# A change to a kernel

A Trainium2 kernel in raw Bass. Each change is traced through the code before it is run; then its result is given, and at the end why.

## The inputs

From the reference program:

~~~python
D_MODEL = 1024
BATCH = 1
SEQ = 512
DEPTH = 1
MIX_WIDTH = 512
RG_BLOCKS = 8
RG_BLOCK = MIX_WIDTH // RG_BLOCKS
RG_C = 8.0
CONV_WIDTH = 4
SB_HEADS = 8
SB_HEAD_DIM = MIX_WIDTH // SB_HEADS
Q_BLOCK = 128
HG_HEADS = 4
HG_KEY_DIM = MIX_WIDTH // HG_HEADS
HG_VAL_DIM = MIX_WIDTH // HG_HEADS
HG_CHUNK = 64
D_FF = 4 * D_MODEL
N_BRANCH = 3
N_NORMS = 4
EPS = 1e-6
LB_FLOOR = 1e-30
IN_WIDTHS = (MIX_WIDTH,) * 8 + (D_MODEL,) * 3
D_IN = 8 * MIX_WIDTH + 3 * D_MODEL
kernel_name = "hybrid_rglru_stickbreak_hgrn2_trunk"
_drawn_inputs = setup_inputs
def setup_inputs(seed: int = 0) -> dict:
    key = jax.random.key(seed)
    ks = jax.random.split(key, 20)
    f32 = jnp.float32
    nrm = lambda k, s: jax.random.normal(k, s, f32)
    x = nrm(ks[0], (BATCH, SEQ, D_MODEL))
    ln_gains = 1.0 + 0.02 * nrm(ks[1], (DEPTH, N_NORMS, D_MODEL))
    w_in = nrm(ks[2], (DEPTH, D_MODEL, D_IN)) * D_MODEL ** -0.5
    conv_w = nrm(ks[3], (DEPTH, CONV_WIDTH, MIX_WIDTH)) * CONV_WIDTH ** -0.5
    conv_b = 0.01 * nrm(ks[4], (DEPTH, MIX_WIDTH))
    rg_w_a = nrm(ks[5], (DEPTH, RG_BLOCKS, RG_BLOCK, RG_BLOCK)) * RG_BLOCK ** -0.5
    rg_b_a = 0.01 * nrm(ks[6], (DEPTH, MIX_WIDTH))
    rg_w_x = nrm(ks[7], (DEPTH, RG_BLOCKS, RG_BLOCK, RG_BLOCK)) * RG_BLOCK ** -0.5
    rg_b_x = 0.01 * nrm(ks[8], (DEPTH, MIX_WIDTH))
    u = jax.random.uniform(ks[9], (DEPTH, MIX_WIDTH), f32, minval=0.9, maxval=0.999)
    p = u ** (1.0 / RG_C)
    rg_lambda = jnp.log(p) - jnp.log1p(-p)
    lb_logits = 0.1 * nrm(ks[10], (DEPTH, MIX_WIDTH))
    hgrn_norm = 1.0 + 0.02 * nrm(ks[11], (DEPTH, HG_VAL_DIM))
    w_branch = nrm(ks[12], (DEPTH, N_BRANCH, MIX_WIDTH, D_MODEL)) * MIX_WIDTH ** -0.5
    w_out = nrm(ks[13], (DEPTH, D_MODEL, D_MODEL)) * D_MODEL ** -0.5
    w_up = nrm(ks[14], (DEPTH, D_MODEL, D_FF)) * D_MODEL ** -0.5
    w_down = nrm(ks[15], (DEPTH, D_FF, D_MODEL)) * D_FF ** -0.5
    return {"x": x, "ln_gains": ln_gains, "w_in": w_in, "conv_w": conv_w, "conv_b": conv_b,
            "rg_w_a": rg_w_a, "rg_b_a": rg_b_a, "rg_w_x": rg_w_x, "rg_b_x": rg_b_x,
            "rg_lambda": rg_lambda, "lb_logits": lb_logits, "hgrn_norm": hgrn_norm,
            "w_branch": w_branch, "w_out": w_out, "w_up": w_up, "w_down": w_down}
def setup_inputs(seed=0):
    import zlib
    import numpy as np
    out = dict(_drawn_inputs(seed))
    spreads = {}
    factors = {}
    for name, (base, spread) in spreads.items():
        noise = np.random.default_rng([zlib.crc32(name.encode()), seed]).standard_normal(out[name].shape)
        drawn = base * np.exp(spread * noise) if base else spread * noise
        out[name] = __import__('jax').numpy.asarray(drawn.astype(out[name].dtype))
    for name, factor in factors.items():
        out[name] = (out[name] * factor).astype(out[name].dtype)
    return out
~~~

## The kernel

This version passes the check below. Parts that the changes do not touch are left out, as marked.

~~~python
from contextlib import ExitStack
import concourse.bass as bass
from concourse import mybir
F32 = mybir.dt.float32
F32R = mybir.dt.float32r
I8 = mybir.dt.int8
ALU = mybir.AluOpType
ACT = mybir.ActivationFunctionType
P = 128
RAW = 4
MRAW = 4
RING = 8
EPS = 1e-6
LB_FLOOR = 1e-30
RG_C = 8.0
EXP_SET = "exp_and_others"
EXP_LN_SET = "natural_log_exp_and_others"
SIGMOID_SET = "sigmoid_and_others"
SILU_SET = "silu_and_others"
SQRT_SET = "sqrt_and_others"
GROUPS = [
    ("tok", 6),
# ... lines 23 to 31 left out
]
G_I, G_RG, G_Q, G_F, G_SQ, G_SK, G_SV = range(7)
G_GA = (7, 9)
G_GB = (11, 12)
G_G = 13
G_GC = (16, 17)
G_OUT = (20, 21)
RG_AT = 4 * G_RG
NS = 4 * len(GROUPS)
UNITS = [2 if kind == "br" else 4 for kind, _ in GROUPS]
FIRST_UNIT = [sum(UNITS[:g]) for g in range(len(GROUPS) + 1)]
NU = FIRST_UNIT[-1]
OWNER = [g for g, n in enumerate(UNITS) for _ in range(n)]
BY_ACT = {G_I, G_SQ, G_SK, G_SV, *G_OUT}
HG_AT = [16 + 4 * h for h in range(4)]
HG_OUT = [21, 25, 29, 34]
ATT_Z = (33, 36, 38, 40, 43, 45, 47, 49)
ATT_S = (36, 38, 40, 43, 45, 47, 49, 51)
ON_AT = 54
YC_AT = 64
LEVELS = (32, 16, 8, 4, 2, 1)
def split_slots():
    at = [[] for _ in range(NS)]
    for g in range(1, len(GROUPS)):
        after_branch = UNITS[g] == 4 and UNITS[g - 1] == 2
        before = UNITS[g] == 2 and UNITS[g + 1] == 4 if g + 1 < len(GROUPS) else False
        for u in range(UNITS[g]):
            if after_branch:
                slot = 4 * (g - 2) + 2 + u if u < 2 else 4 * (g - 1) + u - 2
            else:
                slot = 4 * (g - 1) + (u if before else u * 4 // UNITS[g])
            at[slot].append(FIRST_UNIT[g] + u)
    for u in range(4):
        at[NS - 4 + u].append(NU + u)
    return at
def trunk(nc, x, ln_gains, w_in, conv_w, conv_b, rg_w_a, rg_b_a, rg_w_x, rg_b_x,
          rg_lambda, lb_logits, hgrn_norm, w_branch, w_out, w_up, w_down, out):
    _, S, D = x.shape
    W = conv_b.shape[1]
    FF = w_up.shape[2]
    assert (S, D, W, FF) == (512, 1024, 512, 4096)
    NF = FF // 1024
    SPLIT_AT = split_slots()
# ... lines 75 to 81 left out
    def unit_source(U):
        g = OWNER[U]
        u = U - FIRST_UNIT[g]
        kind, what = GROUPS[g]
        if kind == "br":
            return wbr_v[what[0], what[1], u]
        return wout_v[what, u] if kind == "out" else win_v[what, u]
    with ExitStack() as ctx:
        def sb(name, shape, dt=F32):
            return ctx.enter_context(nc.sbuf_tensor(name, shape, dt))
        def sem(name):
            return ctx.enter_context(nc.semaphore(name))
        whi = sb("whi", [P, RING, 2, 512], F32R)
        wlo = sb("wlo", [P, RING, 2, 512], F32R)
        hhi = sb("hhi", [P, 8, 512], F32R)
        hlo = sb("hlo", [P, 8, 512], F32R)
        yhi = sb("yhi", [P, 8, 512], F32R)
        ylo = sb("ylo", [P, 8, 512], F32R)
        raw = sb("raw", [P, RAW, 2, 512])
        arena = sb("arena", [P, 18944])
        def at(col, *dims):
            n = 1
            for d in dims:
                n *= d
            ap = arena[:, col:col + n]
            if len(dims) == 2:
                ap = ap.rearrange("p (a b) -> p a b", b=dims[1])
            return ap
        XPW = 515
        rg_xp = at(0, 4, XPW)
        rg_xc = at(14336, 4, 512)
        rg_m = at(8192, 4, 512)
# ... lines 114 to 120 left out
        hg_v = at(6144, 4, 512)
# ... lines 122 to 131 left out
        stick = [at(12288, 1280), at(13568, 1280)]
        merged = [at(512 * j, 512) for j in range(4)] + [at(14848 + 512 * j, 512) for j in range(4)]
        gates = [at(2048, 4, 512), at(4096, 4, 512), at(4096, 4, 512), at(2048, 4, 512),
                 at(4096, 4, 512), at(8192, 4, 512)]
        hg_g = at(10240, 4, 512)
        br_t = [at(12288, 512), at(13056, 512)]
        hg_sq = at(12800, 128)
        hgain = at(12928, 128)
        xin = at(0, 4, 1024)
        xn = [at(8192, 1024), at(9216, 1024)]
        xsq = at(10240, 1024)
        gain0 = at(11264, 1024)[0:1]
        par_rows = at(12288, 128)
        ones_row = at(12544, P)[0:1]
# ... lines 146 to 158 left out
        scan_keep = sb("scan_keep", [P, 512])
        NPAR = 36
# ... lines 161 to 168 left out
        ss_half, ms_half = chan[:, 32:36], chan[:, 36:40]
        rstd = sb("rstd", [P, 4])
        hg_ss = sb("hg_ss", [P, 16])
        hg_rstd = sb("hg_rstd", [P, 16])
        dec = sb("dec", [P, 8])
        epsb = sb("epsb", [P, 1])
        pmain = ctx.enter_context(nc.psum_tensor("pmain", [P, 2, 512], F32))
        pside = ctx.enter_context(nc.psum_tensor("pside", [P, 6, 512], F32))
        pz = pside[:, 0:3, :].rearrange("p a n -> p (a n)")
        pyb = pside[:, 3, :]
        ph = [pside[:, 4, :], pside[:, 5, :]]
        raw_in = [sem(f"raw_in{i}") for i in range(RAW)]
        mraw_in = [sem(f"mraw_in{i}") for i in range(MRAW)]
# ... lines 182 to 193 left out
        const_ready = sem("const_ready")
# ... lines 195 to 204 left out
        rg_mult2, rg_mult, rg_out, ya_hi, ya_lo = (
            sem(n) for n in ("rg_mult2", "rg_mult", "rg_out", "ya_hi", "ya_lo"))
        q_sig, f_ln, f_abs, f_lse, f_k, b_ready = (
            sem(n) for n in ("q_sig", "f_ln", "f_abs", "f_lse", "f_k", "b_ready"))
# ... lines 209 to 211 left out
        on_a, on_d, g_ready, oc_ready, oc_t, yc_hi, yc_lo = (
            sem(n) for n in ("on_a", "on_d", "g_ready", "oc_ready", "oc_t", "yc_hi", "yc_lo"))
        z_done, sp_ln, sp_ready, sp_masked, suf_done, w_exp, w_ready, av_done, yb_hi, yb_lo = (
            sem(n) for n in ("z_done", "sp_ln", "sp_ready", "sp_masked", "suf_done", "w_exp", "w_ready",
                             "av_done", "yb_hi", "yb_lo"))
        gate_ready, merged_sum, merged_hi, merged_lo = (
            sem(n) for n in ("gate_ready", "merged_sum", "merged_hi", "merged_lo"))
        relu_done, hid_done, hid_hi, hid_lo = (sem(n) for n in ("relu_done", "hid_done", "hid_hi", "hid_lo"))
        sum_zero, y_done = sem("sum_zero"), sem("y_done")
        block = ctx.enter_context(nc.Block())
        def free_count(s):
            mine = (s // 4) in BY_ACT
            n = sum(1 for r in range(s + 1) if ((r // 4) in BY_ACT) == mine)
            return (act_free if mine else dve_free), n
        LAST = "last round"
        def rnd(f):
            return NF - 1 if f is LAST else f
        def mlp_tile(f, k):
            if type(f) is int and f == 0 and k in (2, 3):
                return pside[:, 4 + k - 2, :]
            return pmain[:, (NS + k) % 2]
        DVE_FREE0 = sum(1 for r in range(NS) if (r // 4) not in BY_ACT)
        def hi_of(t):
            return t.bitcast(F32)
        def halves(buf, m):
            v = buf.rearrange("p (b two m) -> p b two m", two=2, m=m)
            return v[:, :, 0, :], v[:, :, 1, :]
        @block.sync
        def _(sp):
            def load_unit(U):
                if U >= RAW:
                    sp.wait_ge(w_lo, U - RAW + 1)
                sp.dma_start(raw[:, U % RAW], unit_source(U)).then_inc(raw_in[U % RAW], 16)
            def load_x(t):
                sp.dma_start(xin[:, t], x_v[t]).then_inc(x_in[t], 16)
            load_x(0)
            sp.dma_start(gain0, ln_gains[0, 0:1, :]).then_inc(gain0_in, 16)
            load_unit(0)
            load_x(1)
# ... lines 251 to 254 left out
            load_x(3)
            sp.dma_start(par_rows[0:16], conv_w[0].rearrange("k (c p) -> (k c) p", p=P)).then_inc(par_in, 16)
            for i, v in enumerate((conv_b, rg_b_a, rg_b_x, rg_lambda, lb_logits)):
                sp.dma_start(par_rows[16 + 4 * i:20 + 4 * i],
                             v[0].rearrange("(c p) -> c p", p=P)).then_inc(par_in, 16)
            sp.wait_ge(rgw_zero, 1)
            for w, dst in ((rg_w_a, rg_wa), (rg_w_x, rg_wx)):
                for half in range(2):
                    src = w[0].rearrange("(j two) c d -> two c j d", two=2)[half]
                    sp.dma_start(dst[64 * half:64 * half + 64, :, 64 * half:64 * half + 64],
                                 src).then_inc(rgw_in, 16)
            for U in range(RAW, NU):
                if U == FIRST_UNIT[G_GB[1] + 2]:
                    sp.wait_ge(av_done, 8)
                    sp.dma_start(hgain, hgrn_norm[0:1, :].partition_broadcast(P)).then_inc(hgain_in, 16)
                load_unit(U)
            sp.wait_ge(merged_lo, 8)
            for t in range(4):
                sp.dma_start(x1[:, t], x_v[t]).then_inc(x_again, 16)
            for i, g in ((1, gain1), (2, gain2), (3, gain3)):
                sp.dma_start(g, ln_gains[0, i:i + 1, :].partition_broadcast(P)).then_inc(gains_in, 16)
            with sp.Fori(0, NF) as f:
                for g in range(4):
                    for u in range(4):
                        n = 4 * g + u
                        sp.wait_ge(w_lo, 16 * f + (NU + n - MRAW + 1))
                        src = wup_v[f, g, u] if g < 2 else wdn_v[f, g - 2, u]
                        sp.dma_start(mraw[:, n % MRAW], src).then_inc(mraw_in[n % MRAW], 16)
            for t in range(4):
                for half in range(2):
                    c = slice(512 * half, 512 * half + 512)
                    sp.wait_ge(y_done, 2 * t + half + 1)
                    sp.dma_start(out_v[t][:, c], o4[:, t, c]).then_inc(out_sent, 16)
            sp.wait_ge(out_sent, 128)
        @block.gpsimd
        def _(pool):
            count = [0]
            def step(ins):
                count[0] += 1
                ins.then_inc(pool_step, 1)
                pool.wait_ge(pool_step, count[0])
# ... lines 296 to 299 left out
            step(g.affine_select(out=ident[:], in_=ident[:], compare_op=ALU.not_equal, fill=1.0, base=0,
                                 pattern=[[-1, P]], channel_multiplier=1))
            g.memset(nones[:], -1.0).then_inc(const_ready, 1)
            step(g.memset(ntri[:], -1.0))
            step(g.affine_select(out=ntri[:], in_=ntri[:], compare_op=ALU.is_ge, fill=0.0, base=0,
                                 pattern=[[-1, P]], channel_multiplier=1))
            step(g.memset(scan_keep[:], 1.0))
            g.memset(scan_keep[:].rearrange("p (c n) -> p c n", n=64)[:, :, 0:1], 0.0).then_inc(const_ready, 1)
            g.memset(lev_k[1], 0.0)
            g.memset(rg_wa, 0.0)
            g.memset(rg_wx, 0.0).then_inc(rgw_zero, 1)
            step(g.memset(masks[:], 0))
            for l, m in enumerate(LEVELS):
# ... lines 313 to 319 left out
                if l < len(LEVELS) - 1:
                    step(last)
            last.then_inc(const_ready, 1)
            def level_k(h, p):
                if h == 0 and p == 0:
                    pool.wait_ge(f_k, 1)
                if h == 0 and p == 1:
                    pool.wait_ge(f_k, 4)
                    pool.wait_ge(b_ready, 4)
                for i in range(2):
                    r = 2 * p + i
                    if r == 0:
                        continue
                    pool.wait_ge(lev_e, 7 * h + r)
                    if r >= 3:
                        pool.wait_ge(lev_p, 7 * h + r - 1)
                    elif h:
                        pool.wait_ge(lev_p, 7 * h)
                        pool.wait_ge(kd_t, h)
                    if r == 7:
                        g.tensor_tensor(lev_k[i], hg_k[:, h], lev_q[i], ALU.mult).then_inc(lev_ke, 1)
                    else:
                        first = [halves(b, LEVELS[r - 1])[0] for b in (lev_k[i], hg_k[:, h], lev_q[i])]
                        g.tensor_tensor(*first, ALU.mult).then_inc(lev_ke, 1)
            def causal(buf, done):
                diag = buf[:, 0:1152].rearrange("p (b n) -> p b n", n=128)[:, 0:9:4, :]
                g.affine_select(out=diag, in_=diag, compare_op=ALU.is_gt, fill=0.0, base=0,
                                pattern=[[0, 3], [1, P]], channel_multiplier=-1)
                g.affine_select(out=buf[:, 896:1024], in_=buf[:, 896:1024], compare_op=ALU.is_gt, fill=0.0,
                                base=0, pattern=[[1, P]], channel_multiplier=-1).then_inc(done, 1)
            for s in range(NS):
                kind, what = GROUPS[s // 4]
                if kind == "br" and what[0]:
                    d = 4 * what[1] + s % 4
                    pool.wait_ge(*free_count(s))
                    g.tensor_tensor(merged[d], merged[d], br_t[d % 2], ALU.add).then_inc(merged_sum, 1)
                if RG_AT + 2 <= s < RG_AT + 6:
                    j = s - RG_AT - 2
                    pool.wait_ge(rg_sig, 2 * j + 2)
                    g.tensor_tensor(rg_u[:, j], rg_u[:, j], rg_xc[:, j], ALU.mult).then_inc(rg_ix, 1)
                for h, b in enumerate(HG_AT):
                    if b <= s < b + 4:
                        level_k(h, s - b)
                for a in range(8):
                    if s == ATT_S[a]:
                        pool.wait_ge(w_exp, a + 1)
                        causal(stick[a % 2], w_ready)
                for a in range(8):
                    if s == ATT_Z[a]:
                        pool.wait_ge(sp_ready, a + 1)
                        causal(stick[a % 2], sp_masked)
            pool.wait_ge(xn_t, 8)
            g.memset(o4, 0.0).then_inc(sum_zero, 1)
        @block.scalar
        def _(act):
            a_ = nc.scalar
            n = {}
            def mark(ins, s):
                n[s.name] = n.get(s.name, 0) + 1
                ins.then_inc(s, 1)
                n["last"] = (s, n[s.name])
            def after():
                act.wait_ge(*n["last"])
            def step(ins):
                mark(ins, act_step)
            def split_hi(U):
                act.wait_ge(raw_in[U % RAW], 16 * (U // RAW + 1))
                if U >= RING:
                    act.wait_ge(tile_done, 4 * (OWNER[U - RING] + 1))
                mark(a_.activation(whi[:, U % RING], raw[:, U % RAW], ACT.Copy), w_hi)
            def split_hi_mlp(f, u):
                act.wait_ge(mraw_in[u % MRAW], 64 * f + 16 * (u // MRAW + 1))
                act.wait_ge(tile_done, 16 * f + (NS + 4 * (u // 4) - 4))
                a_.activation(whi[:, (NU + u) % RING], mraw[:, u % MRAW], ACT.Copy).then_inc(w_hi, 1)
            loaded = [None]
            def tables(name):
                if loaded[0] != name:
                    a_.preload_act_table_set(name)
                    loaded[0] = name
            def mean_root(t, rest=None):
                mark(a_.activation(ss[:, t:t + 1], ss[:, t:t + 1], ACT.Sqrt, scale=1.0 / D,
                                   bias=epsb[:] if rest is None else rest), rms_done)
            def round_t(dst, t, bank):
                src = pside[:, bank:bank + 2, :].rearrange("p a (b n) -> p (a b) n", n=P)
                mark(a_.activation(dst[:, :, t * P:(t + 1) * P], src, ACT.Copy), h_hi)
            def second_mean(t):
                act.wait_ge(mean_ready, t + 1)
                step(a_.activation(sq, x1[:, t], ACT.Square, accum_out=ss[:, t:t + 1]))
                after()
                mean_root(t)
            tables(SQRT_SET)
            act.wait_ge(const_ready, 1)
            for t in range(4):
                act.wait_ge(x_in[t], 16)
# ... lines 414 to 422 left out
            def channel_constants():
                act.wait_ge(par_ready, 1)
                tables(EXP_LN_SET)
                step(a_.activation(ca, c_lam, ACT.Abs))
                after()
                step(a_.activation(ca, ca, ACT.Exp, scale=-1.0))
                after()
                mark(a_.activation(ca, ca, ACT.Ln, bias=1.0), chan_a)
                act.wait_ge(chan_d, 2)
                mark(a_.activation(ln1mlb, cb, ACT.Ln, bias=1.0, scale=-1.0), chan_a)
                act.wait_ge(chan_d, 3)
                mark(a_.activation(lnlb, cc, ACT.Ln), chan_a)
            def rg_sigmoids(j):
                tables(SIGMOID_SET)
                act.wait_ge(rg_gate, j + 1)
                mark(a_.activation(rg_a[:, j], ph[0], ACT.Sigmoid, bias=c_ba[:, j:j + 1]), rg_sig)
                r_there = n["last"]
                mark(a_.activation(rg_u[:, j], ph[1], ACT.Sigmoid, bias=c_bx[:, j:j + 1]), rg_sig)
                if j == 0:
                    act.wait_ge(chan_d, 1)
                act.wait_ge(*r_there)
                mark(a_.activation(rg_m[:, j], rg_a[:, j], ACT.Tanh, scale=c8n[:, j:j + 1]), rg_tanh)
            def forget_gate(first, second):
                tables(EXP_LN_SET)
                if first is not None:
                    a = f_t[first]
                    act.wait_ge(tile_done, 4 * G_F + first + 1)
                    if first >= 2:
                        act.wait_ge(b_ready, first - 1)
                    step(a_.activation(a, pmain[:, first % 2], ACT.Abs))
                    a_there = n["last"]
                if second is not None:
                    b = f_t[second]
                    act.wait_ge(*free_count(4 * G_F + second))
                    mark(a_.activation(b, hg_b[:, second], ACT.Abs, bias=ln_diff[:, second:second + 1]), f_abs)
                    b_there = n["last"]
                if first is not None:
                    act.wait_ge(*a_there)
                    step(a_.activation(a, a, ACT.Exp, scale=-1.0))
                    a_there = n["last"]
                if second is not None:
                    act.wait_ge(*b_there)
                    step(a_.activation(b, b, ACT.Exp, scale=-1.0))
                    b_there = n["last"]
                if first is not None:
                    act.wait_ge(*a_there)
                    mark(a_.activation(a, a, ACT.Ln, bias=1.0), f_ln)
                if second is not None:
                    act.wait_ge(*b_there)
                    mark(a_.activation(b, b, ACT.Ln, bias=1.0), f_lse)
                    mark(a_.activation(hg_k[:, second], hg_k[:, second], ACT.Exp, scale=-1.0,
                                       bias=ln1mlb[:, second:second + 1]), f_k)
            def level_exp(h, p):
                for i in range(2):
                    r = 2 * p + i
                    if r == 0:
                        continue
                    act.wait_ge(lev_d, 7 * h + r)
                    if r == 7:
                        mark(a_.activation(lev_q[i], lev_q[i], ACT.Exp, scale=-1.0), lev_e)
                    else:
                        first, second = halves(lev_q[i], LEVELS[r - 1])
                        a_.activation(first, first, ACT.Exp, scale=-1.0)
                        mark(a_.activation(second, second, ACT.Exp), lev_e)
                if p == 3:
                    if h:
                        act.wait_ge(o_done, h)
                        act.wait_ge(st_ready, 7 * h)
                    step(a_.activation(dec[:], hg_b[:, h].rearrange("p (c n) -> p c n", n=64)[:, :, 63], ACT.Exp))
                    mark(a_.activation(qb, hg_b[:, h], ACT.Exp), kd_ready)
            for s in range(NS):
                g, j = divmod(s, 4)
                for U in SPLIT_AT[s]:
                    if U < NU:
                        split_hi(U)
                    else:
                        split_hi_mlp(0, U - NU)
                for h, b in enumerate(HG_AT):
                    if b <= s < b + 4:
                        level_exp(h, s - b)
                if s == 4 * G_F + 4:
                    forget_gate(None, 3)
                ps = pmain[:, s % 2]
                if g in BY_ACT or g == G_Q:
                    act.wait_ge(tile_done, s + 1)
                if g == G_Q:
                    tables(SIGMOID_SET)
                    mark(a_.activation(hg_q[:, j], ps, ACT.Sigmoid), q_sig)
                if RG_AT + 2 <= s < RG_AT + 6:
# ... lines 512 to 528 left out
                if g == G_SV:
                    mark(a_.activation(sb_v[:, j], ps, ACT.Copy), act_free)
                if s == RG_AT + 7:
                    tables(SQRT_SET)
                    act.wait_ge(rg_mult2, 2)
                    mark(a_.activation(rg_m, rg_m, ACT.Sqrt), rg_mult)
                if s == RG_AT + 10:
                    act.wait_ge(rg_out, 4)
                    mark(a_.activation(yhi[:, 0:4], rg_m, ACT.Copy), ya_hi)
                for h, b in enumerate(HG_AT):
                    if s == b + 3:
                        act.wait_ge(kd_t, h + 1)
                        if h:
                            act.wait_ge(kv_done, h)
                        mark(a_.activation(kdt, pside[:, 0, :].rearrange("p (a b) -> p a b", b=P), ACT.Copy), kd_ready)
                for a in range(8):
                    if s == ATT_S[a]:
# ... lines 546 to 548 left out
                        if a % 2:
                            act.wait_ge(av_done, a + 1)
                            mark(a_.activation(yhi[:, 4 + a // 2], pyb, ACT.Copy), yb_hi)
                for a in range(8):
                    if s == ATT_Z[a]:
# ... lines 554 to 556 left out
                        if a >= 2:
                            act.wait_ge(av_done, a - 1)
                        elif a == 0:
                            act.wait_ge(lev_p, 28)
# ... lines 561 to 568 left out
                for k, gg in enumerate((*G_GA, *G_GB, *G_GC)):
                    if s == 4 * gg + 3:
                        tables(SIGMOID_SET)
                        act.wait_ge(dve_free, free_count(s)[1])
                        buf = gates[k]
                        mark(a_.activation(buf, buf, ACT.Sigmoid), gate_ready)
                if s == 4 * G_G + 3:
                    tables(SILU_SET)
                    act.wait_ge(dve_free, free_count(s)[1])
                    mark(a_.activation(hg_g, hg_g, ACT.Silu), g_ready)
                if s == ON_AT:
                    act.wait_ge(o_ready, 4)
                    act.wait_ge(av_done, 8)
                    for i in range(16):
                        t, h = divmod(i, 4)
                        step(a_.activation(hg_sq, hg_v[:, t, h * P:(h + 1) * P], ACT.Square,
                                           accum_out=hg_ss[:, i:i + 1]))
                        after()
                    tables(SQRT_SET)
                    mark(a_.activation(hg_ss[:], hg_ss[:], ACT.Sqrt, bias=epsb[:], scale=1.0 / P), on_a)
                for t in range(4):
                    if s == YC_AT + t:
                        act.wait_ge(oc_t, t + 1)
                        mark(a_.activation(yhi[:, 0:4, t * P:(t + 1) * P],
                                           pside[:, t % 2].rearrange("p (a b) -> p a b", b=P), ACT.Copy), yc_hi)
                if GROUPS[g][0] == "br" and GROUPS[g][1][0] == 2:
                    d = 4 * GROUPS[g][1][1] + j
                    act.wait_ge(merged_sum, 8 + d + 1)
                    mark(a_.activation(hhi[:, d], merged[d], ACT.Copy), merged_hi)
                if g in G_OUT:
                    half = g - G_OUT[0]
                    if half == 0 and j == 0:
                        act.wait_ge(merged_lo, 8)
                        tables(SQRT_SET)
                    part = o4[:, j, 512 * half:512 * half + 512]
# ... lines 604 to 623 left out
            def mlp(f, g):
                for j in range(4):
# ... lines 626 to 629 left out
                    if g < 2:
# ... lines 631 to 633 left out
                        act.wait_ge(hid_done, 8 * rnd(f) + (k + 1))
                        a_.activation(hhi[:, k], hid[k % 2], ACT.Copy).then_inc(hid_hi, 1)
                    elif f is LAST:
                        half = g - 2
# ... lines 638 to 655 left out
        def _(dve):
            v = nc.vector
            n = {}
            def mark(ins, s):
                n[s.name] = n.get(s.name, 0) + 1
                ins.then_inc(s, 1)
                n["last"] = (s, n[s.name])
            def after():
                dve.wait_ge(*n["last"])
            def step(ins):
                mark(ins, dve_step)
            def split_lo(U):
                dve.wait_ge(w_hi, U + 1)
                mark(v.tensor_tensor(wlo[:, U % RING], raw[:, U % RAW], whi[:, U % RING].bitcast(F32), ALU.subtract), w_lo)
            def split_lo_mlp(f, u):
                dve.wait_ge(w_hi, 16 * f + (NU + u + 1))
                v.tensor_tensor(wlo[:, (NU + u) % RING], mraw[:, u % MRAW],
                                whi[:, (NU + u) % RING].bitcast(F32), ALU.subtract).then_inc(w_lo, 1)
            def take(dst, s):
                dve.wait_ge(tile_done, s + 1)
                mark(v.tensor_copy(dst, pmain[:, s % 2]), dve_free)
            def half_to_mean(t, n_sums):
                dve.wait_ge(half_sum, n_sums)
                mark(v.tensor_scalar(ms_half[:, t:t + 1], ss_half[:, t:t + 1], 1.0 / D, EPS, ALU.mult, ALU.add), half_mean)
            def norm_scale(dst, src, t, gain, done):
                step(v.reciprocal(rstd[:, t:t + 1], ss[:, t:t + 1]))
                after()
                mark(v.scalar_tensor_tensor(dst, src, rstd[:, t:t + 1], gain, ALU.mult, ALU.mult), done)
            def rest_t(hi, lo, t, bank):
                src = pside[:, bank:bank + 2, :].rearrange("p a (b n) -> p (a b) n", n=P)
                mark(v.tensor_tensor(lo[:, :, t * P:(t + 1) * P], src, hi[:, :, t * P:(t + 1) * P].bitcast(F32),
                                     ALU.subtract), h_lo)
# ... lines 688 to 725 left out
            def forget_gate_first(h):
                ps = pmain[:, h % 2]
                dve.wait_ge(f_ln, h + 1)
                step(v.scalar_tensor_tensor(hg_b[:, h], ps, 0.0, f_t[h], ALU.min, ALU.subtract))
                mark(v.scalar_tensor_tensor(hg_k[:, h], ps, 0.0, f_t[h], ALU.max, ALU.add), dve_free)
            def forget_gate_second(h):
                dve.wait_ge(f_abs, h + 1)
                step(v.tensor_scalar(hg_b[:, h], hg_b[:, h], ln1mlb[:, h:h + 1], lnlb[:, h:h + 1], ALU.add, ALU.max))
                after()
                dve.wait_ge(f_lse, h + 1)
                step(v.tensor_tensor(f_t[h], f_t[h], hg_b[:, h], ALU.add))
                after()
                mark(v.tensor_tensor_scan(hg_b[:, h], scan_keep[:], f_t[h], 0.0, ALU.mult, ALU.add), b_ready)
            def level_prep(h, p):
                for i in range(2):
                    r = 2 * p + i
                    if r == 0:
                        continue
                    if 8 * h + r >= 2:
                        prev = 8 * h + r - 2
                        if prev % 8:
                            dve.wait_ge(lev_ke, 7 * (prev // 8) + prev % 8)
                        if prev % 8 not in (0, 7):
                            dve.wait_ge(lev_p, 7 * (prev // 8) + prev % 8 + 1)
                    if r == 7:
                        b64 = hg_b[:, h].rearrange("p (c n) -> p c n", n=64)
                        mark(v.tensor_tensor(lev_q[i].rearrange("p (c n) -> p c n", n=64), b64,
                                             b64[:, :, 63:64].to_broadcast((P, 8, 64)), ALU.subtract), lev_d)
                    else:
                        m = LEVELS[r - 1]
                        bb = hg_b[:, h].rearrange("p (c n) -> p c n", n=2 * m)
                        mark(v.tensor_tensor(lev_q[i].rearrange("p (c n) -> p c n", n=2 * m), bb,
                                             bb[:, :, m - 1:m].to_broadcast((P, S // (2 * m), 2 * m)),
                                             ALU.subtract), lev_d)
                for i in range(2):
                    r = 2 * p + i
                    if r in (0, 7):
                        continue
                    dve.wait_ge(lev_e, 7 * h + r)
                    dst = halves(lev_q[i], LEVELS[r - 1])[1]
                    mark(v.tensor_tensor(dst, halves(hg_q[:, h], LEVELS[r - 1])[1], dst, ALU.mult), lev_qe)
                if p == 3:
                    dve.wait_ge(kd_ready, 2 * h + 1)
                    mark(v.tensor_tensor(qb, hg_q[:, h], qb, ALU.mult), lev_qe)
            def merged_rest(d):
                dve.wait_ge(merged_hi, d + 1)
                mark(v.tensor_tensor(hlo[:, d], merged[d], hhi[:, d].bitcast(F32), ALU.subtract), merged_lo)
            def level_merge(h, p):
# ... lines 774 to 787 left out
                        second[1] = second[1].to_broadcast((P, 4, P // (2 * LEVELS[r - 1]), LEVELS[r - 1]))
                        mark(v.copy_predicated(*second), lev_m)
            for s in range(NS):
                g, j = divmod(s, 4)
                for U in SPLIT_AT[s]:
                    split_lo(U) if U < NU else split_lo_mlp(0, U - NU)
                for h, b in enumerate(HG_AT):
                    if b <= s < b + 4:
                        if s == HG_AT[0]:
                            dve.wait_ge(*free_count(4 * G_Q + 3))
                            dve.wait_ge(const_ready, 3)
                            dve.wait_ge(b_ready, 1)
                        if s == HG_AT[0] + 1:
                            dve.wait_ge(b_ready, 4)
                        level_prep(h, s - b)
                if s == 4 * G_F + 4:
                    forget_gate_second(3)
                    dve.wait_ge(ya_hi, 1)
                    mark(v.tensor_tensor(ylo[:, 0:4], rg_m, yhi[:, 0:4].bitcast(F32), ALU.subtract), ya_lo)
                ps = pmain[:, s % 2]
                if s == 3:
# ... lines 809 to 822 left out
                if g == G_F:
                    if j == 0:
                        dve.wait_ge(const_ready, 2)
                    forget_gate_first(j)
                    if j:
# ... lines 828 to 871 left out
                            dve.wait_ge(lev_qe, 28)
                        take(gates[k][:, j], s)
                if g == G_G:
                    if j == 0:
                        dve.wait_ge(z_done, 8)
                    take(hg_g[:, j], s)
                for a in range(8):
                    if s == ATT_S[a] and a % 2:
                        dve.wait_ge(yb_hi, a // 2 + 1)
                        mark(v.tensor_tensor(ylo[:, 4 + a // 2], pyb, yhi[:, 4 + a // 2].bitcast(F32), ALU.subtract), yb_lo)
                for a in range(8):
                    if s == ATT_Z[a]:
                        dve.wait_ge(sp_ln, a + 1)
                        mark(v.scalar_tensor_tensor(stick[a % 2], pz[:, 0:1280], 0.0, stick[a % 2],
                                                    ALU.max, ALU.add), sp_ready)
                if GROUPS[g][0] == "br":
                    branch, half = GROUPS[g][1]
                    d = 4 * half + j
                    dve.wait_ge(gate_ready, 2 * branch + half + 1)
                    gate = gates[2 * branch + half][:, j]
                    dve.wait_ge(tile_done, s + 1)
                    if branch == 0:
                        mark(v.tensor_tensor(merged[d], ps, gate, ALU.mult), dve_free)
                    else:
                        if d >= 2 or branch == 2:
                            dve.wait_ge(merged_sum, 8 * (branch - 1) + d - 1)
                        mark(v.tensor_tensor(br_t[d % 2], ps, gate, ALU.mult), dve_free)
                    if branch == 2 and d:
                        merged_rest(d - 1)
                if s == ON_AT + 1:
                    dve.wait_ge(on_a, 1)
                    dve.wait_ge(hgain_in, 16)
                    step(v.reciprocal(hg_rstd[:], hg_ss[:]))
                    after()
                    for i in range(16):
                        t, h = divmod(i, 4)
                        o = hg_v[:, t, h * P:(h + 1) * P]
                        mark(v.scalar_tensor_tensor(o, o, hg_rstd[:, i:i + 1], hgain, ALU.mult, ALU.mult), on_d)
                if s == 4 * G_G + 3:
                    dve.wait_ge(g_ready, 1)
                    dve.wait_ge(on_d, 16)
                    for t in range(4):
                        mark(v.tensor_tensor(hg_v[:, t], hg_v[:, t], hg_g[:, t], ALU.mult), oc_ready)
                if s == 4 * G_OUT[0]:
                    merged_rest(7)
                for t in range(4):
                    if s == YC_AT + t:
                        dve.wait_ge(yc_hi, t + 1)
                        mark(v.tensor_tensor(ylo[:, 0:4, t * P:(t + 1) * P],
                                             pside[:, t % 2].rearrange("p (a b) -> p a b", b=P),
                                             yhi[:, 0:4, t * P:(t + 1) * P].bitcast(F32), ALU.subtract), yc_lo)
# ... lines 923 to 944 left out
            def mlp(f, g):
                if g == 2:
                    dve.wait_ge(sum_zero, 1)
                for j in range(4):
# ... lines 949 to 951 left out
                    if g < 2:
# ... lines 953 to 955 left out
                        v.scalar_tensor_tensor(hid[k % 2], mlp_tile(f, k), 0.0, relu[k % 2],
                                               ALU.max, ALU.mult).then_inc(hid_done, 1)
                        dve.wait_ge(hid_hi, 8 * rnd(f) + (k + 1))
                        v.tensor_tensor(hlo[:, k], hid[k % 2], hhi[:, k].bitcast(F32), ALU.subtract).then_inc(hid_lo, 1)
                    else:
                        half = g - 2
                        part = o4[:, j, 512 * half:512 * half + 512]
                        dve.wait_ge(tile_done, 16 * rnd(f) + (NS + k + 1))
                        v.tensor_tensor(part, part, mlp_tile(f, k), ALU.add).then_inc(dve_free, 1)
                        if f is LAST and half == 0:
                            half_to_mean(j, 4 + j + 1)
# ... lines 967 to 983 left out
        def _(pe):
            mm = nc.tensor.matmul
            def product(dst, left, right, k, last_k):
                mm(dst, left[0], right[0], start=(k == 0), stop=False)
                mm(dst, left[0], right[1], start=False, stop=False)
                return mm(dst, left[1], right[0], start=False, stop=(k == last_k))
            def ring(U0, k):
                U = (U0 + k // 2) % RING
                return whi[:, U, k % 2], wlo[:, U, k % 2]
            def transposes(src, dst_bank, nk):
                for k in range(nk):
                    last = nc.tensor.transpose(pside[:, dst_bank + k // 4, (k % 4) * P:(k % 4 + 1) * P],
                                               src[:, k * P:(k + 1) * P], ident[:])
                return last
            pe.wait_ge(const_ready, 1)
            pe.wait_ge(gain0_in, 16)
            for c in range(2):
                last = mm(pside[:, 4 + c, :], ones_row, gain0[:, 512 * c:512 * c + 512], start=True, stop=True)
            last.then_inc(gain0_ready, 1)
            def h_tile(t):
                pe.wait_ge(xn_ready, t + 1)
                if t >= 2:
                    pe.wait_ge(h_lo, t - 1)
                transposes(xn[t % 2], 2 * (t % 2), 8).then_inc(xn_t, 1)
            def main(s):
                g, j = divmod(s, 4)
                kind = GROUPS[g][0]
                if s >= 2:
                    pe.wait_ge(*free_count(s - 2))
                dst = pmain[:, s % 2]
                nk = 4 if kind == "br" else 8
                y0 = 0 if kind != "br" else (0, 4, 0)[GROUPS[g][1][0]]
                for k in range(nk):
                    if j == 0 and k % 2 == 0:
                        pe.wait_ge(w_lo, FIRST_UNIT[g] + k // 2 + 1)
                    if kind == "out" and s == 4 * G_OUT[0]:
                        pe.wait_ge(merged_lo, k + 1)
# ... lines 1021 to 1031 left out
            def rg_gates(j):
                pe.wait_ge(rg_conv, j + 1)
                if j == 0:
                    pe.wait_ge(rgw_in, 64)
                    pe.wait_ge(par_ready, 1)
                else:
                    pe.wait_ge(rg_sig, 2 * j)
                mm(ph[0], rg_wa[:, j], rg_xc[:, j], start=True, stop=True)
                mm(ph[1], rg_wx[:, j], rg_xc[:, j], start=True, stop=True).then_inc(rg_gate, 1)
            def levels(h, p):
                for i in range(2):
# ... lines 1043 to 1049 left out
                    if r == 0:
                        pe.wait_ge(b_ready, h + 1)
                        pe.wait_ge(f_k, h + 1)
                        pe.wait_ge(*free_count(4 * G_Q + 3))
                        kk, qq = hg_k[:, h], hg_q[:, h]
                    else:
# ... lines 1056 to 1060 left out
                    else:
                        pe.wait_ge(lev_m, 7 * h + max(r - 1, 0))
                    for t in range(4):
                        c = slice(t * P, (t + 1) * P)
# ... lines 1065 to 1085 left out
            def state_products(h):
                pe.wait_ge(st_ready, 7 * (h + 1))
                pe.wait_ge(lev_qe, 7 * (h + 1))
                for c in range(1, 8):
                    rows = slice(64 * (c % 2), 64 * (c % 2) + 64)
                    last = mm(pyb[rows, (c // 2) * P:(c // 2 + 1) * P], qb[:, 64 * c:64 * c + 64],
                              states[:, c - 1], start=False, stop=(c == 7), skip_group_check=True)
                last.then_inc(o_done, 1)
            Z_AT = (0, 512, 1024, 896)
            def att_z(a):
                rows = slice(64 * (a % 2), 64 * (a % 2) + 64)
                if a == 0:
                    pe.wait_ge(act_free, free_count(4 * G_SV + 3)[1])
                    pe.wait_ge(st_ready, 28)
                    pe.wait_ge(kd_ready, 8)
                else:
                    pe.wait_ge(w_exp, a)
                for b in (0, 1, 3, 2):
                    last = mm(pz[:, Z_AT[b]:Z_AT[b] + S - P * b], sb_k[rows, a // 2, b * P:(b + 1) * P],
                              sb_q[rows, a // 2, b * P:S], start=(b != 3), stop=False, skip_group_check=True)
                last.then_inc(z_done, 1)
            def att_suffix(a):
                pe.wait_ge(sp_masked, a + 1)
                sp_ = stick[a % 2]
                for b in range(4):
                    for c in range(b, 4):
                        last = mm(pz[:, Z_AT[b] + P * (c - b):Z_AT[b] + S - P * b],
                                  ntri[:] if c == b else nones[:], sp_[:, Z_AT[c]:Z_AT[c] + S - P * c],
                                  start=False, stop=(c == 3), skip_group_check=True)
                last.then_inc(suf_done, 1)
            def att_out(a):
                pe.wait_ge(w_ready, a + 1)
                if a == 0:
                    pe.wait_ge(o_ready, 4)
                elif a % 2 == 0:
                    pe.wait_ge(yb_lo, a // 2)
                rows = slice(64 * (a % 2), 64 * (a % 2) + 64)
                for b in range(4):
                    last = mm(pyb[rows, b * P:S], sb_v[:, b, 64 * a:64 * a + 64],
                              stick[a % 2][:, Z_AT[b]:Z_AT[b] + S - P * b],
                              start=(b == 0), stop=(b == 3), skip_group_check=True)
                last.then_inc(av_done, 1)
            def h2_tile(t):
                pe.wait_ge(xn_ready, 4 + t + 1)
                if t >= 2:
                    pe.wait_ge(h_lo, 4 + t - 1)
                transposes(o4[:, t], 2 * (t % 2), 8).then_inc(xn_t, 1)
# ... lines 1133 to 1219 left out
_INS = ["x", "ln_gains", "w_in", "conv_w", "conv_b", "rg_w_a", "rg_b_a", "rg_w_x", "rg_b_x", "rg_lambda",
        "lb_logits", "hgrn_norm", "w_branch", "w_out", "w_up", "w_down"]
def kernel(**inputs):
# ... lines 1223 to 1228 left out
    for name in _INS:
        a = _np.ascontiguousarray(inputs[name])
        arrays[f"in_{name}"] = a
        args.append(nc.dram_tensor(f"in_{name}", a.shape, _mybir.dt.from_np(a.dtype), kind="ExternalInput").ap())
    shape = inputs["x"].shape
    args.append(nc.dram_tensor("out_x", shape, _mybir.dt.float32, kind="ExternalOutput").ap())
# ... lines 1235 to 1238 left out
~~~

## The check

Each version is built for the chip and then run in the instruction-level simulator with its race detector on. The run must end, and the outputs must be finite and agree with the reference within bounds. A version can fail by a data race, a semaphore race, a deadlock, NaN or inf, wrong values, a read of memory that it has not written, or a refusal by the build. The simulator fills memory that was never written with NaN and refuses most reads of bytes that still belong to an earlier tile. The race detector takes semaphore waits and drains, with what follows from them, as order. Queue order serves between TensorE's matmuls and transposes, except in the row-tile case below; on another engine it does not order a compute instruction's write after an earlier compute instruction's read, whatever the distance. It also counts as data races, when nothing orders them, two engines on one PSUM bank and 32-partition quadrant, reads included; two matmuls from different row tiles of one tiling mode into one bank and quadrant; and two Pool instructions in which different Q7 cores both read or both write the same 16 partitions, the cores being counted from each operand's start partition. A wait on an engine's compute instruction covers its earlier compute instructions. Most reads of SBUF or PSUM bytes last written under another tensor's name are refused, padding included.

## Change 1, to the kernel above

~~~diff
--- before.py
+++ after.py
@@ -35,6 +35,7 @@
 G_GB = (11, 12)
 G_G = 13
 G_GC = (16, 17)
+G_C = 18
 G_OUT = (20, 21)
 RG_AT = 4 * G_RG
 NS = 4 * len(GROUPS)
@@ -44,11 +45,13 @@
 OWNER = [g for g, n in enumerate(UNITS) for _ in range(n)]
 BY_ACT = {G_I, G_SQ, G_SK, G_SV, *G_OUT}
 HG_AT = [16 + 4 * h for h in range(4)]
+LEVEL_AT = {(15 if (h, p) == (0, 0) else HG_AT[h] + p): (h, p)
+            for h in range(4) for p in range(4)}
 HG_OUT = [21, 25, 29, 34]
 ATT_Z = (33, 36, 38, 40, 43, 45, 47, 49)
 ATT_S = (36, 38, 40, 43, 45, 47, 49, 51)
-ON_AT = 54
-YC_AT = 64
+ON_AT = 52
+YC_AT = 65
 LEVELS = (32, 16, 8, 4, 2, 1)
 def split_slots():
     at = [[] for _ in range(NS)]
@@ -135,8 +138,6 @@
                  at(4096, 4, 512), at(8192, 4, 512)]
         hg_g = at(10240, 4, 512)
         br_t = [at(12288, 512), at(13056, 512)]
-        hg_sq = at(12800, 128)
-        hgain = at(12928, 128)
         xin = at(0, 4, 1024)
         xn = [at(8192, 1024), at(9216, 1024)]
         xsq = at(10240, 1024)
@@ -172,6 +173,7 @@
         hg_rstd = sb("hg_rstd", [P, 16])
         dec = sb("dec", [P, 8])
         epsb = sb("epsb", [P, 1])
+        hgain = scan_keep[:, 0:P]
         pmain = ctx.enter_context(nc.psum_tensor("pmain", [P, 2, 512], F32))
         pside = ctx.enter_context(nc.psum_tensor("pside", [P, 6, 512], F32))
         pz = pside[:, 0:3, :].rearrange("p a n -> p (a n)")
@@ -264,8 +266,8 @@
                     sp.dma_start(dst[64 * half:64 * half + 64, :, 64 * half:64 * half + 64],
                                  src).then_inc(rgw_in, 16)
             for U in range(RAW, NU):
-                if U == FIRST_UNIT[G_GB[1] + 2]:
-                    sp.wait_ge(av_done, 8)
+                if U == FIRST_UNIT[G_GB[0]]:
+                    sp.wait_ge(b_ready, 4)
                     sp.dma_start(hgain, hgrn_norm[0:1, :].partition_broadcast(P)).then_inc(hgain_in, 16)
                 load_unit(U)
             sp.wait_ge(merged_lo, 8)
@@ -357,9 +359,8 @@
                     j = s - RG_AT - 2
                     pool.wait_ge(rg_sig, 2 * j + 2)
                     g.tensor_tensor(rg_u[:, j], rg_u[:, j], rg_xc[:, j], ALU.mult).then_inc(rg_ix, 1)
-                for h, b in enumerate(HG_AT):
-                    if b <= s < b + 4:
-                        level_k(h, s - b)
+                if s in LEVEL_AT:
+                    level_k(*LEVEL_AT[s])
                 for a in range(8):
                     if s == ATT_S[a]:
                         pool.wait_ge(w_exp, a + 1)
@@ -497,11 +498,12 @@
                         split_hi(U)
                     else:
                         split_hi_mlp(0, U - NU)
-                for h, b in enumerate(HG_AT):
-                    if b <= s < b + 4:
-                        level_exp(h, s - b)
+                if s in LEVEL_AT:
+                    level_exp(*LEVEL_AT[s])
                 if s == 4 * G_F + 4:
                     forget_gate(None, 3)
+                    act.wait_ge(rg_out, 4)
+                    mark(a_.activation(yhi[:, 0:4], rg_m, ACT.Copy), ya_hi)
                 ps = pmain[:, s % 2]
                 if g in BY_ACT or g == G_Q:
                     act.wait_ge(tile_done, s + 1)
@@ -532,9 +534,6 @@
                     tables(SQRT_SET)
                     act.wait_ge(rg_mult2, 2)
                     mark(a_.activation(rg_m, rg_m, ACT.Sqrt), rg_mult)
-                if s == RG_AT + 10:
-                    act.wait_ge(rg_out, 4)
-                    mark(a_.activation(yhi[:, 0:4], rg_m, ACT.Copy), ya_hi)
                 for h, b in enumerate(HG_AT):
                     if s == b + 3:
                         act.wait_ge(kd_t, h + 1)
@@ -578,12 +577,13 @@
                     mark(a_.activation(hg_g, hg_g, ACT.Silu), g_ready)
                 if s == ON_AT:
                     act.wait_ge(o_ready, 4)
-                    act.wait_ge(av_done, 8)
                     for i in range(16):
                         t, h = divmod(i, 4)
-                        step(a_.activation(hg_sq, hg_v[:, t, h * P:(h + 1) * P], ACT.Square,
-                                           accum_out=hg_ss[:, i:i + 1]))
-                        after()
+                        if i == 8:
+                            after()
+                        step(a_.activation(ph[i // 4 % 2][:, h * P:(h + 1) * P], hg_v[:, t, h * P:(h + 1) * P],
+                                           ACT.Square, accum_out=hg_ss[:, i:i + 1]))
+                    after()
                     tables(SQRT_SET)
                     mark(a_.activation(hg_ss[:], hg_ss[:], ACT.Sqrt, bias=epsb[:], scale=1.0 / P), on_a)
                 for t in range(4):
@@ -591,8 +591,8 @@
                         act.wait_ge(oc_t, t + 1)
                         mark(a_.activation(yhi[:, 0:4, t * P:(t + 1) * P],
                                            pside[:, t % 2].rearrange("p (a b) -> p a b", b=P), ACT.Copy), yc_hi)
-                if GROUPS[g][0] == "br" and GROUPS[g][1][0] == 2:
-                    d = 4 * GROUPS[g][1][1] + j
+                d = s - 4 * G_C - 1
+                if 0 <= d < 8:
                     act.wait_ge(merged_sum, 8 + d + 1)
                     mark(a_.activation(hhi[:, d], merged[d], ACT.Copy), merged_hi)
                 if g in G_OUT:
@@ -791,15 +791,14 @@
                 g, j = divmod(s, 4)
                 for U in SPLIT_AT[s]:
                     split_lo(U) if U < NU else split_lo_mlp(0, U - NU)
-                for h, b in enumerate(HG_AT):
-                    if b <= s < b + 4:
-                        if s == HG_AT[0]:
-                            dve.wait_ge(*free_count(4 * G_Q + 3))
-                            dve.wait_ge(const_ready, 3)
-                            dve.wait_ge(b_ready, 1)
-                        if s == HG_AT[0] + 1:
-                            dve.wait_ge(b_ready, 4)
-                        level_prep(h, s - b)
+                if s in LEVEL_AT:
+                    if LEVEL_AT[s] == (0, 0):
+                        dve.wait_ge(*free_count(4 * G_Q + 3))
+                        dve.wait_ge(const_ready, 3)
+                        dve.wait_ge(b_ready, 1)
+                    if LEVEL_AT[s] == (0, 1):
+                        dve.wait_ge(b_ready, 4)
+                    level_prep(*LEVEL_AT[s])
                 if s == 4 * G_F + 4:
                     forget_gate_second(3)
                     dve.wait_ge(ya_hi, 1)
@@ -875,15 +874,6 @@
                     if j == 0:
                         dve.wait_ge(z_done, 8)
                     take(hg_g[:, j], s)
-                for a in range(8):
-                    if s == ATT_S[a] and a % 2:
-                        dve.wait_ge(yb_hi, a // 2 + 1)
-                        mark(v.tensor_tensor(ylo[:, 4 + a // 2], pyb, yhi[:, 4 + a // 2].bitcast(F32), ALU.subtract), yb_lo)
-                for a in range(8):
-                    if s == ATT_Z[a]:
-                        dve.wait_ge(sp_ln, a + 1)
-                        mark(v.scalar_tensor_tensor(stick[a % 2], pz[:, 0:1280], 0.0, stick[a % 2],
-                                                    ALU.max, ALU.add), sp_ready)
                 if GROUPS[g][0] == "br":
                     branch, half = GROUPS[g][1]
                     d = 4 * half + j
@@ -896,23 +886,35 @@
                         if d >= 2 or branch == 2:
                             dve.wait_ge(merged_sum, 8 * (branch - 1) + d - 1)
                         mark(v.tensor_tensor(br_t[d % 2], ps, gate, ALU.mult), dve_free)
-                    if branch == 2 and d:
-                        merged_rest(d - 1)
+                    if branch == 2 and d >= 2:
+                        merged_rest(d - 2)
+                for a in range(8):
+                    if s == ATT_S[a] and a % 2:
+                        dve.wait_ge(yb_hi, a // 2 + 1)
+                        mark(v.tensor_tensor(ylo[:, 4 + a // 2], pyb, yhi[:, 4 + a // 2].bitcast(F32), ALU.subtract), yb_lo)
+                for a in range(8):
+                    if s == ATT_Z[a]:
+                        dve.wait_ge(sp_ln, a + 1)
+                        mark(v.scalar_tensor_tensor(stick[a % 2], pz[:, 0:1280], 0.0, stick[a % 2],
+                                                    ALU.max, ALU.add), sp_ready)
                 if s == ON_AT + 1:
                     dve.wait_ge(on_a, 1)
                     dve.wait_ge(hgain_in, 16)
                     step(v.reciprocal(hg_rstd[:], hg_ss[:]))
                     after()
-                    for i in range(16):
+                if s in (ON_AT + 1, ON_AT + 2):
+                    for i in range(8 * (s - ON_AT - 1), 8 * (s - ON_AT)):
                         t, h = divmod(i, 4)
                         o = hg_v[:, t, h * P:(h + 1) * P]
                         mark(v.scalar_tensor_tensor(o, o, hg_rstd[:, i:i + 1], hgain, ALU.mult, ALU.mult), on_d)
-                if s == 4 * G_G + 3:
-                    dve.wait_ge(g_ready, 1)
-                    dve.wait_ge(on_d, 16)
-                    for t in range(4):
-                        mark(v.tensor_tensor(hg_v[:, t], hg_v[:, t], hg_g[:, t], ALU.mult), oc_ready)
+                t = s - YC_AT + 1
+                if 0 <= t < 4:
+                    if t == 0:
+                        dve.wait_ge(g_ready, 1)
+                        dve.wait_ge(on_d, 16)
+                    mark(v.tensor_tensor(hg_v[:, t], hg_v[:, t], hg_g[:, t], ALU.mult), oc_ready)
                 if s == 4 * G_OUT[0]:
+                    merged_rest(6)
                     merged_rest(7)
                 for t in range(4):
                     if s == YC_AT + t:
~~~

### Trace

Step 1. The hunks, in order.
- `G_C = 18` is new.
- `LEVEL_AT` maps slot 15 to (0,0) and `HG_AT[h] + p` to (h,p) otherwise. `ON_AT` goes 54 to 52, `YC_AT` 64 to 65.
- `hg_sq` and `hgain` leave the arena; `hgain` becomes `scan_keep[:, 0:P]`.
- SP loads `hgain` before the units of group 11 after `b_ready` 4, instead of in group 12 after `av_done` 8.
- Pool, ACT and DVE use `LEVEL_AT`. The ACT copy marking `ya_hi` moves from slot 14 to slot 16.
- ACT squares go to PSUM `ph` (banks 4 and 5); the `av_done` 8 wait and most of the `after()` calls go.
- ACT's `merged_hi` copies move to `d = s - 4 * G_C - 1`.
- DVE: attention blocks follow the branch block, `merged_rest` lags by two, the normalisation is split over slots 53 and 54, and the `oc_ready` products go to slots 64 to 67.

Step 2. `hgain` in `scan_keep`. Could the DMA overwrite a mask still being read? The readers are `v.tensor_tensor_scan(hg_b[:, h], scan_keep[:], ...)`, marked `b_ready`, for h = 0..3. SP waits for `b_ready` 4, so all four are complete. The Pool memsets precede them through `const_ready` 2. The tensor name is the same, and DVE waits for `hgain_in` 16 before reading. `b_ready` 4 comes from DVE slot 16, which needs no unit of group 11. No hazard here.

Step 3. Level (0,0) in slot 15. DVE waits for its own `dve_free` count, `const_ready` 3 and `b_ready` 1, then writes `lev_q[1]` (r = 1, with 8h + r = 1, so no reuse wait) and marks `lev_d` 1. ACT's `level_exp(0, 0)` waits for `lev_d` 1 and marks `lev_e` 1; DVE's second loop waits for `lev_e` 1. Each engine reaches these at the top of its slot 15, so no circle is visible. Pool waits for `f_k` 1 and `lev_e` 1. The (0,1) prep stays at slot 17 with its `b_ready` 4 wait. The arena column of `lev_q` and the ACT calls in lines 512 to 528 are left out, so an alias with `f_t` cannot be examined from the printed lines.

Step 4. `ya_hi` in slot 16. ACT runs `forget_gate(None, 3)`, waits for `rg_out` 4 and copies `rg_m`. DVE in slot 16 runs `forget_gate_second(3)`, fed by that same ACT call, and then waits for `ya_hi` 1. ACT's gate comes first in ACT order, so both proceed.

Step 5. Squares in `ph`. i = 0..3 write bank 4, columns 0 to 511; i = 4..7 write bank 5. At i = 8 bank 4 is reused, after `after()` on step 7, and a wait on an instruction covers the earlier ones. i = 12..15 reuse bank 5 behind the same wait. The final `after()` precedes the Sqrt that reads `hg_ss`. The output is fp32 and ScalarE may write 4-byte dtypes to PSUM, as the Trainium skill's PSUM page states, so the operand is legal.

The printed earlier users of `ph` are the gate matmuls of slots 6 to 9. Whether head-state work uses `ph` sits in partly hidden lines; ACT does wait for `o_ready` 4.

Step 6. The lost `av_done` 8 waits. Does `br_t`, over `stick[0]`, lose its order? ACT slot 51 (a = 7) waits for `av_done` 8 before `yb_hi` 4; DVE slot 51 waits for `yb_hi` 4; `br_t` is first written in a later DVE slot. Order survives, and `hg_sq` no longer lies there.

Step 7. Normalisation and `oc`. Slot 53 does `on_a`, `hgain_in`, reciprocal, `after()`, then i = 0..7; slot 54 does i = 8..15, giving `on_d` 16. Slot 64 (t = 0) waits for `g_ready` 1 and `on_d` 16; t = 1..3 follow in slots 65 to 67. ACT and DVE drain transposes in slots 65 to 68. DVE in slot 65 issues product 1 before its `yc_hi` 1 wait. The PE transposes are among left-out lines, so their exact slot stays open. `hg_g` occupies columns 10240 to 12287, clear of `gates[5]`, which ends at 10240.

Step 8. The `merged_hi` copies. With G_C = 18, 4 * G_C + 1 = 73. Slot 73 gives d = 0, slot 76 gives d = 3, slot 79 gives d = 6, and slot 80 gives d = 7. Formerly d = 7 ran in slot 79, the last branch slot. Slot 80 is 4 * 20, the first slot of `G_OUT[0]`.

For d = 0..6 the copy needs `merged_sum` 9 + d from Pool, which follows the product in DVE slot 72 + d. DVE's `merged_rest(d - 2)` in slot 72 + d needs `merged_hi` d - 1, from ACT slot 71 + d. For the last of these, slot 79: `merged_rest(5)` needs `merged_hi` 6, from ACT slot 78. These close.

Step 9. Does d = 7 run in time on ACT in slot 80? Earlier in the same slot body stands `if g in BY_ACT or g == G_Q: act.wait_ge(tile_done, s + 1)`. `BY_ACT` contains `*G_OUT`, so g = 20 qualifies and ACT waits for `tile_done` 81. The copy of `merged[7]`, which would raise `merged_hi` to 8, is issued after that wait.

Step 10. What raises `tile_done` to 81? DVE's `take` waits for `s + 1` after tile s, so 81 means tile 80. PE's `main(80)` has `nk` = 8 for kind "out" and, for each k, `if kind == "out" and s == 4 * G_OUT[0]: pe.wait_ge(merged_lo, k + 1)`. At k = 7 it needs `merged_lo` 8.

`merged_lo` 8 comes from `merged_rest(7)` in DVE slot 80, whose first line is `dve.wait_ge(merged_hi, d + 1)`, with d = 7: `merged_hi` 8. `merged_rest(6)` passes, since ACT slot 79 raises `merged_hi` to 7; `merged_rest(7)` does not.

The circle is: ACT waits for tile 80; PE waits in tile 80 for `merged_lo` 8; DVE waits for `merged_hi` 8; the ACT copy that raises it stands behind ACT's wait. Could a left-out tail of `main` signal early? The increment marks the finished tile, which every consumer of `pmain` relies on, and the k = 7 wait precedes that tile's last products. The old slot 79 avoided this because it comes before ACT's wait for tile 80, which stands in slot 80.

Step 11. Weighing. The circle in steps 9 and 10 uses printed lines and holds on every schedule. The spots left open (the `lev_q` column, the PE transpose slot, head-state use of `ph`) give no demonstrated fault. Slots up to 79 appear able to run, and then ACT, DVE and PE should stop together in slot 80. The forecast is a deadlock.

Verdict before the run: it deadlocks (chance of passing: 3 in 100).

### Result

The version deadlocked.

~~~text
DeadlockException: Deadlock detected!
simulate(): machine quiescent with 50 timeline(s) still parked — deadlock:
  core 0 I-1255: parked on SemWait { wait: SyncWait { sync_type: semaphore, id: 121, ant_name: Some("tile_done"), wait_mode: sem_ge_imm, wait_value: Some(81), wait_reg: None }, receive_overhead_ns: 4 }
  core 0 I-219: parked on SemWait { wait: SyncWait { sync_type: semaphore, id: 192, ant_name: Some("merged_lo"), wait_mode: sem_ge_imm, wait_value: Some(8), wait_reg: None }, receive_overhead_ns: 0 }
  core 0 I-2451: parked on SemWait { wait: SyncWait { sync_type: semaphore, id: 191, ant_name: Some("merged_hi"), wait_mode: sem_ge_imm, wait_value: Some(8), wait_reg: None }, receive_overhead_ns: 7 }
[cut]
~~~

## Trying a fix

Steps 9 and 10 found it: `tile_done` 81 is ACT's wait in slot 80, `merged_lo` 8 is SP's wait for the count that PE also needs in `main(80)`, and `merged_hi` 8 is DVE's in `merged_rest(7)`. The message is cut after these three of 50 parked timelines. The d = 7 copy must precede ACT's tile wait.

~~~diff
--- before.py
+++ after.py
@@ -505,4 +505,8 @@
                     act.wait_ge(rg_out, 4)
                     mark(a_.activation(yhi[:, 0:4], rg_m, ACT.Copy), ya_hi)
+                d = s - 4 * G_C - 1
+                if 0 <= d < 8:
+                    act.wait_ge(merged_sum, 8 + d + 1)
+                    mark(a_.activation(hhi[:, d], merged[d], ACT.Copy), merged_hi)
                 ps = pmain[:, s % 2]
                 if g in BY_ACT or g == G_Q:
@@ -592,8 +596,4 @@
                         mark(a_.activation(yhi[:, 0:4, t * P:(t + 1) * P],
                                            pside[:, t % 2].rearrange("p (a b) -> p a b", b=P), ACT.Copy), yc_hi)
-                d = s - 4 * G_C - 1
-                if 0 <= d < 8:
-                    act.wait_ge(merged_sum, 8 + d + 1)
-                    mark(a_.activation(hhi[:, d], merged[d], ACT.Copy), merged_hi)
                 if g in G_OUT:
                     half = g - G_OUT[0]
~~~

The d = 7 copy now needs only `merged_sum` 16, which Pool raises in slot 79 without tile 80. DVE can then raise `merged_lo` to 8, PE can finish tile 80, and ACT's `tile_done` 81 wait can pass. Counts and the one-slot lag stay. In slots 73 to 79 the printed ACT work keeps its order. The remaining risk is a race or wrong value from the change's other moves, whose partners are partly left out; that risk is moderate. Chance of passing: 84 in 100.

The patched version passed the check.

The run confirms that the three-wait cycle is gone and that no further fault stops the check; the patched version was not run on a chip. The patch cures the fault: copy 7 is issued before ACT's wait for tile 80, with no wait added or dropped and nothing of the change given up. The change's other hunks passed only together, so none is proven alone.

## Why change 1 failed

The rule comes from the code: each engine's stream is in order, so a copy on which a tile depends must stand ahead of its engine's own wait for that tile. Before the change, copy 7 ran in slot 79, ahead of ACT's wait for tile 80 in slot 80, so no such wait preceded it. A chip would hang by the same three waits (not run).

The trace in hindsight. The forecast of a deadlock was right. Steps 9 and 10 decided it, and they hold.

Step 5 is false in "The printed earlier users of `ph` are the gate matmuls": the `gain0` matmuls into `pside[:, 4 + c, :]` use the same banks 4 and 5, and the `rg_sigmoids` reads are printed too. The conclusion is unaffected. Step 1 is false in "instead of in group 12": the old condition is `FIRST_UNIT[G_GB[1] + 2]` with `G_GB[1]` = 12, so the load stood before the units of group 14. The forecast does not rest on it.

Steps 3, 5 and 7 left doubts resting on left-out lines: the `lev_q` column, head-state use of `ph`, the PE transpose slot. The patched version keeps those changes and passed, so the check found no fault there.

To carry over. When a producer is moved later on an in-order engine, check whether any wait that now stands ahead of it depends on what that producer signals, and trace the last iteration too, where the group kind may change.
